# A change to a kernel

A Trainium2 kernel in raw Bass. Each change is traced through the code before it is run; then its result is given, and at the end why.

## The inputs

From the reference program:

~~~python
D_MODEL = 1024
BATCH = 1
SEQ = 256
DEPTH = 2
HEAD_DIM = 64
BRANCH_WIDTH = 256
N_BRANCH = 4
SB_HEADS = 4
Q_BLOCK = 128
S5_GROUPS = 16
S5_GROUP_CH = 16
S5_STATE = 64
S5_WIDTH = S5_GROUPS * S5_GROUP_CH
GLA_HEADS = 4
GLA_DK = 32
GLA_DV = 64
GLA_GATE_RANK = 16
GLA_GATE_NORM = 16.0
GLA_CHUNK = 64
DSA_HEADS = 4
DSA_PATTERNS = ((128, 1), (512, 4), (2048, 16))
DSA_BLOCK = 128
ROPE_THETA = 10000.0
D_FF = 2816
RMS_EPS = 1e-6
IN_SPLITS = (
    3 * SB_HEADS * HEAD_DIM,
    S5_WIDTH,
    GLA_HEADS * GLA_DK,
    GLA_HEADS * GLA_DK,
    GLA_HEADS * GLA_DV,
    GLA_HEADS * GLA_DV,
    GLA_GATE_RANK,
    3 * DSA_HEADS * HEAD_DIM,
    N_BRANCH * D_MODEL,
)
IN_WIDTH = sum(IN_SPLITS)
kernel_name = "hybrid_gated_four_mixer_macaron"
~~~

The reference program's inputs, by name, type and shape:

~~~text
x: float32 [1, 256, 1024]
ffn1_norm: float32 [2, 1024]
ffn1_w_in: float32 [2, 1024, 5632]
ffn1_w_out: float32 [2, 2816, 1024]
mix_norm: float32 [2, 1024]
w_in: float32 [2, 1024, 6672]
s5_lam_re: float32 [2, 16, 64]
s5_lam_im: float32 [2, 16, 64]
s5_log_step: float32 [2, 16]
s5_b_re: float32 [2, 16, 64, 16]
s5_b_im: float32 [2, 16, 64, 16]
s5_c_re: float32 [2, 16, 16, 64]
s5_c_im: float32 [2, 16, 16, 64]
s5_d: float32 [2, 16, 16]
s5_w_glu: float32 [2, 256, 512]
gla_w_gate: float32 [2, 16, 128]
gla_b_gate: float32 [2, 128]
gla_norm: float32 [2, 256]
dsa_q_norm: float32 [2, 64]
dsa_k_norm: float32 [2, 64]
w_branch: float32 [2, 4, 256, 1024]
w_out: float32 [2, 1024, 1024]
ffn2_norm: float32 [2, 1024]
ffn2_w_in: float32 [2, 1024, 5632]
ffn2_w_out: float32 [2, 2816, 1024]
~~~

## The kernel

This version passes the check below. Parts that the changes do not touch are left out, as marked.

~~~python
import math
from contextlib import ExitStack
import numpy as np
import concourse.bass as bass
from concourse import mybir
F32 = mybir.dt.float32
F32R = mybir.dt.float32r
ACT = mybir.ActivationFunctionType
ALU = mybir.AluOpType
AX = mybir.AxisListType
P = 128
LAYERS = 2
T = 256
D = 1024
KT = D // P
# ... lines 16 to 18 left out
HEADS = 4
EPS = 1e-6
BLK = 2048
HALF = BLK // 2
QUARTER = BLK // 4
RING = 3
FFN_BLOCKS = FT + FT // 2
SEQ = ["s5u", "sbq", "sbk", "gqk", "dq", "dk", (0, 1), "sbv", "gv", (0, 0), "dv", "gr", (1, 0), (1, 1),
       (0, 2), (0, 3), (1, 2), (1, 3), (2, 0), (2, 1), (2, 2), (2, 3),
       (3, 0), "out0", (3, 1), "out1", (3, 2), "out2", (3, 3), "out3"]
NSEQ = len(SEQ)
# ... lines 30 to 32 left out
PER_LAYER = 2 * FFN_BLOCKS + MIX_BLOCKS
assert PER_LAYER % RING == 0 and FFN_BLOCKS % RING == 0 and MIX_BLOCKS % RING == 0
NATURAL = {"dq", "dk", "sbv", "dv", "gv"}
SLOT = {name: m for m, name in enumerate(SEQ)}
GATES = [x for x in SEQ if isinstance(x, tuple)]
NGATE = len(GATES)
def is_gate(m):
    return isinstance(SEQ[m], tuple)
def is_branch(m):
    return m in (SLOT["out0"], SLOT["out1"], SLOT["out2"], SLOT["out3"])
# ... lines 43 to 48 stand in the diff
def bank_of(m):
    return EVACUATED.index(m) % 2
# ... lines 51 to 63 stand in the diff
ATT = T + P
# ... lines 65 to 68 left out
ST = STATES // P
# ... lines 70 to 88 left out
class PER:
    w_hi = 2 * PER_LAYER
    w_lo = 2 * PER_LAYER
# ... lines 92 to 107 left out
    evac_v = len(EVACUATED) - len(NATURAL)
# ... lines 109 to 113 left out
    s5_tab = 1
    s5_r = 1
    s5_rden = 1
    s5_coef = 1
# ... lines 118 to 120 left out
    s5_scan = ST // 2
    s5_state = ST
# ... lines 123 to 125 left out
    s5_gelu = 1
# ... lines 127 to 136 stand in the diff
    gg = 1
    gg_evac = 1
    gla_z = 1
    gla_ln = 1
    gla_zread = 1
    gla_mid = 1
# ... lines 143 to 149 stand in the diff
    gla_ss = 1
# ... lines 151 to 159 left out
    dsa_s = HEADS
    dsa_max = 2
    dsa_r = 2
    rope_tab = 1
# ... lines 164 to 170 stand in the diff
    b_lo = 4
    pb_half = 4
    gated = 8
# ... lines 174 to 181 stand in the diff
TWO_PI = 2 * math.pi
# ... lines 183 to 187 left out
class Steps:
    def __init__(self, eng, sem, layer, per):
        self.eng, self.sem, self.layer, self.per, self.n = eng, sem, layer, per, 0
    def mark(self, ins):
        ins.then_inc(self.sem, 1)
        self.n += 1
        return self.n
    def wait(self, n):
        self.eng.wait_ge(self.sem, self.layer * self.per + n)
    def link(self, ins):
        self.wait(self.mark(ins))
def build(nc, x_in, stream, params_in, const_in, out):
    ctx = ExitStack()
    with ctx:
        def sb(name, shape, dt=F32):
            return ctx.enter_context(nc.sbuf_tensor(name, shape, dt))
        def sem(name):
            return ctx.enter_context(nc.semaphore(name))
        raw = sb("raw", [P, RING, BLK])
        w_hi = sb("w_hi_t", [P, RING, BLK], F32R)
        w_lo = sb("w_lo_t", [P, RING, BLK], F32R)
# ... lines 209 to 211 left out
        G = sb("G", [P, 4, KT, T])
# ... lines 213 to 218 left out
        attA = sb("attA", [P, HEADS, ATT])
        attB = sb("attB", [P, HEADS, ATT])
# ... lines 221 to 238 left out
        gq = attB[:, :, :].rearrange("p h c -> p (h c)")[:, 4 * T:5 * T]
# ... lines 240 to 254 left out
        mix_hi = [(h_hi if dt < 2 else u_hi)[:, dt, :] for dt in range(KT)]
# ... lines 256 to 262 stand in the diff
        ropeX = yb[:, :, :, :].rearrange("p a b t -> p (a b t)").rearrange("p (t h d) -> p t h d", t=2, h=8)
# ... lines 264 to 269 left out
        banks = ctx.enter_context(nc.psum_tensor("banks", [P, 8, 512], F32))
# ... lines 271 to 273 left out
        s.w_lo = sem("w_lo")
# ... lines 275 to 304 left out
        s.evac_v = sem("evac_v")
# ... lines 306 to 310 left out
        s.s5_tab = sem("s5_tab")
        s.s5_r = sem("s5_r")
        s.s5_rden = sem("s5_rden")
        s.s5_coef = sem("s5_coef")
# ... lines 315 to 317 left out
        s.s5_scan = sem("s5_scan")
        s.s5_state = sem("s5_state")
# ... lines 320 to 325 left out
        s.sb_z = sem("sb_z")
        s.sb_ln = sem("sb_ln")
        s.sb_sp = sem("sb_sp")
        s.sb_acc = sem("sb_acc")
        s.sb_exp = sem("sb_exp")
        s.sb_w = sem("sb_w")
# ... lines 332 to 335 left out
        s.gla_z = sem("gla_z")
        s.gla_ln = sem("gla_ln")
        s.gla_zread = sem("gla_zread")
# ... lines 339 to 342 left out
        s.gla_attm = sem("gla_attm")
# ... lines 344 to 360 left out
        s.dsa_exp = sem("dsa_exp")
# ... lines 362 to 367 stand in the diff
        s.b_lo = sem("b_lo")
# ... lines 369 to 383 left out
        def c(name, rows=P):
            a, n = CONST[name]
            return cst[0:rows, a:a + n]
        def p_(name):
            a, n = PARAM[name]
            return prm[:, a:a + n]
        eps_c, half_pi_c, one_c = (c("scalars")[:, i:i + 1] for i in range(3))
        block = ctx.enter_context(nc.Block())
        @block.sync
        def _(sp):
# ... lines 394 to 412 left out
            for n in range(2):
                sp.wait_ge(s.w_lo, 2 * RING + 2 + 2 * n)
                load(RING + n, n)
            sp.dma_start(prm[:, NGAIN:NPARAM], params_in[0][:, NGAIN:NPARAM]).then_inc(s_params, 16)
            sp.wait_ge(s.w_lo, 2 * RING + 6)
            load(RING + 2, 2)
            sp.dma_start(cst[:, NFIRST:NCONST], const_in[:, NFIRST:NCONST]).then_inc(s_rest, 16)
            for layer in range(LAYERS):
                def next_three(n0):
                    for slot in range(RING):
                        sp.wait_ge(s.w_lo, layer * PER.w_lo + 2 * n0 + 2 * slot + 2)
# ... lines 424 to 440 left out
        def _(pe):
# ... lines 442 to 452 left out
            def single(o, st, mv, start=True, stop=True):
                return pe.matmul(o, st, mv, start=start, stop=stop, skip_group_check=True)
# ... lines 455 to 457 left out
            for layer in range(LAYERS):
                def block_ready(b):
                    pe.wait_ge(s.w_lo, layer * PER.w_lo + 2 * b + 8)
                def in_part(b, slot, bank, where, kts, tiles=2):
                    for kt in kts:
                        for ct in range(tiles):
                            last = kt == KT - 1 and ct == tiles - 1
                            three(banks[:, bank, ct * T:(ct + 1) * T], w(slot, kt * 256 + ct * P, P),
                                  act_tiles(kt, where=where), kt == 0 and ct == 0, last, s.w_used if last else None)
                def in_block(b, slot, bank, where=0, tiles=2):
                    block_ready(b)
                    in_part(b, slot, bank, where, range(KT), tiles)
# ... lines 470 to 489 left out
                def very_first_three(bank):
# ... lines 491 to 497 left out
                    for j in range(3):
                        for q in (2, 3):
# ... lines 500 to 502 left out
                            else:
                                pe.wait_ge(s.w_lo, 2 * RING + 2 * j + 2)
# ... lines 505 to 519 left out
                def sum_squares(norm):
# ... lines 521 to 523 left out
                    if 3 * layer + norm in BY_ROW:
                        single(banks[:, 3, 0:T], c("neg_ones"), squares[0][:, 0, :]).then_inc(s.ss, 1)
# ... lines 526 to 539 left out
                def ffn(f, b0):
# ... lines 541 to 553 left out
                        very_first_three(4)
# ... lines 555 to 561 stand in the diff
                        pe.wait_ge(s.h_ab, layer * PER.h_ab + FT * f + 2 * i - 1)
                        wide_block(b0 + 3 * i - 1, (b0 + 2) % 3, 4, f)
                        out_block(i - 1, b0 + 3 * i, b0 % 3, False)
# ... lines 565 to 572 left out
                def mixer():
                    b0 = FFN_BLOCKS
# ... lines 575 to 585 left out
                    def s5_in(pairs):
                        pair = pairs[0]
                        if pair == 0:
# ... lines 589 to 598 stand in the diff
                                a = PARAM["s5_b"][0] + (part * 2 + i // 4) * P
                                bank = (4 if i // 2 == 1 else 6) + i % 2
                                ins = single(banks[:, bank, part * T:(part + 1) * T], prm[q:q + 32, a:a + P],
                                             s5u[q:q + 32, i // 4, :], part == 0, True)
                        ins.then_inc(s.s5_p, 1)
# ... lines 604 to 610 stand in the diff
                                q = 32 * (i % 4)
                                o = banks[q:q + 32, 3, half * T:(half + 1) * T]
                                ins = single(o, s5c[:, part, i, :], st_of[i // 2][:, i % 2, part, :],
                                             part == 0 and half == 0, part == 1)
                        ins.then_inc(s.s5_y, 1)
                    def sb_scores():
                        pe.wait_ge(s.evac_v, layer * PER.evac_v + NTH[SLOT["sbk"]])
                        pe.wait_ge(s.s5_rot, layer * PER.s5_rot + 2)
                        pe.wait_ge(s.gg_evac, layer * PER.gg_evac + 1)
# ... lines 620 to 626 stand in the diff
                        single(banks[:, bank, T:ATT], c("neg_suffix"), attA[:, h, T:ATT], False, True) \
# ... lines 628 to 634 stand in the diff
                            for jt in range(1 if i < 4 else 2):
                                col = GC * i if jt == 0 else T + GC * i - P
                                for h in range(HEADS):
# ... lines 638 to 641 left out
                    def dsa_scores():
# ... lines 643 to 645 left out
                        for h in range(HEADS):
                            bank = banks[:, DSA_BANK[h], :]
                            single(bank[:, 0:P], hd(dqT, h, 0, P), hd(dkT, h, 0, P))
                            single(bank[:, P:ATT], hd(dqT, h, P, P), hd(dkT, h, 0, T), False).then_inc(s.dsa_s, 1)
                    def dsa_turn(h):
# ... lines 651 to 654 left out
                        ins.then_inc(s.dsa_pt, 1)
                    def gate_channels():
                        pe.wait_ge(s.gg_w, layer * PER.gg_w + 1)
                        for half in range(2):
                            for j in range(4):
                                kt = 4 * half + j
                                a = PARAM["w_gg"][0] + 16 * kt
                                ins = single(banks[32 * j:32 * j + 32, 2, T:2 * T], prm[:, a:a + 32], hT[:, kt, :],
                                             half == 0, half == 1)
                        ins.then_inc(s.gg, 1)
                    def pieces(m):
                        if m == 1:
# ... lines 667 to 677 stand in the diff
                            pe.wait_ge(s.evac_a, layer * PER.evac_a + NTH[SLOT["sbv"]])
# ... lines 679 to 685 stand in the diff
                        if m == 14:
                            pe.wait_ge(s.gla_sq, layer * PER.gla_sq + 1)
                            single(banks[:, 4, :], c("head_ones"), gn[:, 1, :]).then_inc(s.gla_ss, 1)
                            pe.wait_ge(s.dsa_rope, layer * PER.dsa_rope + 1)
                            pe.wait_ge(s.s5_rot, layer * PER.s5_rot + ST // 2)
                            for side in range(2):
                                for pair in range(2):
                                    for tt in range(2):
                                        ins = pe.transpose(
                                            banks[:, 6 + side, pair * T + tt * P:pair * T + (tt + 1) * P],
                                            dqk[:, tt, 4 * side + 2 * pair:4 * side + 2 * pair + 2, :]
                                            .rearrange("p h d -> p (h d)"), c("ident"))
# ... lines 698 to 709 stand in the diff
                            pe.wait_ge(s.gla_v, layer * PER.gla_v + 1)
# ... lines 711 to 737 left out
                    for m in range(NSEQ):
# ... lines 739 to 745 left out
                        if m >= 2:
                            prev = EVACUATED[EVACUATED.index(m) - 2]
                            if BY_ACT[prev]:
                                pe.wait_ge(s.evac_a, layer * PER.evac_a + NTH[prev])
                            else:
                                pe.wait_ge(s.evac_v, layer * PER.evac_v + NTH[prev])
# ... lines 752 to 767 left out
                    pe.wait_ge(s.evac_v, layer * PER.evac_v + PER.evac_v)
# ... lines 769 to 787 left out
        def _(act):
# ... lines 789 to 849 left out
            for layer in range(LAYERS):
# ... lines 851 to 859 left out
                def hidden_hi(f, j, buf, k=None, slot=None, hi=h_hi):
# ... lines 861 to 863 left out
                    act.activation(hi[:, buf, :], hf[:, buf, :], ACT.Copy).then_inc(s.h_hi, 1)
                def first_root(n):
# ... lines 866 to 868 left out
                    act.activation(U[:, 5, :], U[:, 5, :], ACT.Exp, scale=-0.5).then_inc(s.y0_row, 1)
                def ffn(f):
# ... lines 871 to 890 left out
                    if f == 0:
                        act.wait_ge(s_params, (layer + 1) * 16)
                        act.activation(s5n[:, 0, :], p_("log_step"), ACT.Exp).then_inc(s.s5_exp, 1)
# ... lines 894 to 904 left out
                    if f == 0:
# ... lines 906 to 910 left out
                        act.activation(s5n[:, 2, :], s5n[:, 1, :], ACT.Exp).then_inc(s.s5_r, 1)
# ... lines 912 to 935 left out
# ... lines 936 to 955 stand in the diff
                def evacuate(m):
                    bank = banks[:, bank_of(m), :]
                    name = SEQ[m]
                    act.wait_ge(s.w_used, layer * PER.w_used + FFN_BLOCKS + m + 1 + RING)
                    act.wait_ge(s.rstd, BY_COLUMN.index(3 * layer + 1) + 1)
                    for tt in range(2):
# ... lines 962 to 966 left out
                        ins = act.activation(dst, bank[:, tt * BW:(tt + 1) * BW], ACT.Copy,
# ... lines 968 to 986 stand in the diff
                            act.activation(kd[:, at:at + n], gB[:, 0, 0:n], ACT.Exp, scale=-1.0 / 16,
                                           bias=gmid[:, 0, i:i + 1])
# ... lines 989 to 995 stand in the diff
                        act.wait_ge(s.dsa_ms, layer * PER.dsa_ms + 1)
                        own.link(act.activation(dms[:, 2, :], dms[:, 1, :], ACT.Ln))
                        act.activation(dms[:, 2, :], dms[:, 2, :], ACT.Exp, scale=-0.5).then_inc(s.dsa_y0, 1)
# ... lines 999 to 1001 left out
                    if m == 13:
                        act.wait_ge(s.gla_o, layer * PER.gla_o + 1)
                        act.activation(gn[:, 0, :], banks[:, 2, :], ACT.Copy).then_inc(s.gla_oc, 1)
                        act.activation(gn[:, 1, :], banks[:, 2, :], ACT.Square).then_inc(s.gla_sq, 1)
                        act.wait_ge(s.evac_v, layer * PER.evac_v + NTH[SLOT["gr"]])
                        act.activation(gn[:, 2, :], gr[:, :, :].rearrange("p a t -> p (a t)"), ACT.Tanh, scale=0.5) \
                            .then_inc(s.gla_tanh, 1)
                    if m == 14:
                        act.wait_ge(s.dsa_t, layer * PER.dsa_t + 1)
                        act.activation(dqT, banks[:, 6, :], ACT.Copy, scale=0.125).then_inc(s.dsa_qk, 1)
                        act.activation(dkT, banks[:, 7, :], ACT.Copy).then_inc(s.dsa_qk, 1)
# ... lines 1013 to 1021 left out
                    if m == 15:
# ... lines 1023 to 1033 stand in the diff
                    if m == 20:
# ... lines 1035 to 1037 left out
                        act.activation(s5g[:, 1, :], banks[:, 5, :], ACT.Tanh, scale=0.25).then_inc(s.s5_sig, 1)
# ... lines 1039 to 1042 left out
                def dilated_weights(h0):
                    act.wait_ge(s.dsa_r, layer * PER.dsa_r + h0 // 2 + 1)
# ... lines 1045 to 1048 left out
                def mixed_hi(dt):
                    act.wait_ge(s.mixed, layer * PER.mixed + dt + 1)
                    if dt == 2:
                        act.wait_ge(s.w_used, layer * PER.w_used + FFN_BLOCKS + SLOT[LAST_OF_U] + 1 + RING)
                    act.activation(mix_hi[dt], U[:, dt, :], ACT.Copy, scale=0.5).then_inc(s.m_hi, 1)
                def mixer():
                    k0 = FFN_BLOCKS // RING
                    for m in range(NSEQ):
                        if BY_ACT[m]:
                            evacuate(m)
                        if is_branch(m):
# ... lines 1060 to 1064 left out
                                mixed_hi(dt)
# ... lines 1066 to 1075 stand in the diff
                    for o in range(len(OUT_TILES) - 1):
                        m = NSEQ + o
# ... lines 1078 to 1089 left out
        def _(dve):
            dve.sem_inc(s.w_lo, 2 * RING)
            def half_rest(layer, k, slot, half):
                a = half * HALF
                dve.wait_ge(s.w_hi, layer * PER.w_hi + 2 * (k * RING + slot) + half + 1)
                dve.tensor_tensor(w_lo[:, slot, a:a + HALF], raw[:, slot, a:a + HALF],
                                  w_hi[:, slot, a:a + HALF].bitcast(F32), ALU.subtract) \
                    .then_inc(s.w_lo, 2 if one_tile(k, slot) else 1)
            def rest_of_weights(layer, k, slot):
                half_rest(layer, k, slot, 0)
                if not one_tile(k, slot):
                    half_rest(layer, k, slot, 1)
            def split_pair(stage, name, q, where=0):
                dve.wait_ge(s.u_hi, 4 * stage + q + 1)
                for kt in (2 * q, 2 * q + 1):
                    ins = dve.scalar_tensor_tensor(out=in_lo[where][:, kt, :], in0=hT[:, kt, :],
# ... lines 1106 to 1109 left out
            def add_squares(done):
# ... lines 1111 to 1121 left out
                one = squares[0][:, 0, :]
                dve.tensor_tensor(one, one, squares[0][:, 1, :], ALU.add).then_inc(s.sq_sum, 1)
            dve.wait_ge(s_gain, 16)
            def first_u(n):
# ... lines 1126 to 1128 left out
                for kt in range(a, b):
                    if kt >= 2 and kt % 2 == 0:
                        dve.wait_ge(s.u_hi, kt // 2 + 1)
                    ins = dve.scalar_tensor_tensor(out=u_lo[:, kt, :], in0=hT[:, kt, :],
# ... lines 1133 to 1169 left out
            for layer in range(LAYERS):
# ... lines 1171 to 1219 left out
                def scale(f, j, buf, k, slot, bank=None):
# ... lines 1221 to 1242 left out
                def ffn(f):
# ... lines 1244 to 1292 left out
                    def residual(q):
                        if q < 3:
                            dve.wait_ge(s.ffn_acc, layer * PER.ffn_acc + 3 * f + q + 1)
                        else:
                            dve.wait_ge(s.w_used, layer * PER.w_used + RING * (k0 + FT // 2 - 1) + 2 + 1 + RING)
                        dve.scalar_tensor_tensor(out=hT[:, 2 * q:2 * q + 2, :].rearrange("p a t -> p (a t)"),
                                                 in0=banks[:, q, :], scalar=0.5,
                                                 in1=hT[:, 2 * q:2 * q + 2, :].rearrange("p a t -> p (a t)"),
                                                 op0=ALU.mult, op1=ALU.add).then_inc(s.res, 1)
# ... lines 1302 to 1304 left out
                    if last:
                        for q in range(4):
                            residual(q)
                        return
                    rest_of_weights(layer, k0 + i + 1, 0)
# ... lines 1310 to 1324 stand in the diff
                    dve.wait_ge(s.s5_p, layer * PER.s5_p + max(1, pair))
# ... lines 1326 to 1332 stand in the diff
                    wide = lambda r: r[:, i:i + 2, :].unsqueeze(2).to_broadcast([P, 2, 2, T])
                    dve.tensor_tensor(x[:, :, 0, :, :], bank, wide(rotC), ALU.mult)
                    dve.tensor_tensor(x[:, :, 1, :, :], bank, wide(rotS), ALU.mult).then_inc(s.s5_rot, 1)
                def s5_add(pair):
                    dve.wait_ge(s.s5_rot, layer * PER.s5_rot + pair + 1)
                    x = s5x_of[pair]
                    re, im = x[:, :, 0, 0, :], x[:, :, 0, 1, :]
                    dve.tensor_tensor(re, re, x[:, :, 1, 1, :], ALU.add)
                    dve.tensor_tensor(im, im, x[:, :, 1, 0, :], ALU.subtract).then_inc(s.s5_x, 1)
                def s5_scan(pair):
                    dve.wait_ge(s.s5_x, layer * PER.s5_x + pair + 1)
                    x = s5x_of[pair]
                    for i in (2 * pair, 2 * pair + 1):
                        decay = s5n[:, 2, i:i + 1].to_broadcast([P, T])
                        for part in range(2):
                            ins = dve.tensor_tensor_scan(x[:, i % 2, 1, part, :], decay, x[:, i % 2, 0, part, :],
                                                         0.0, ALU.mult, ALU.add)
                    ins.then_inc(s.s5_scan, 1)
# ... lines 1351 to 1355 left out
                def dilated_softmax(h):
                    two = slice(h, h + 2)
# ... lines 1358 to 1365 left out
                def dilated_factors(h):
                    two = slice(h, h + 2)
# ... lines 1368 to 1407 stand in the diff
                        own.link(dve.tensor_tensor_scan(gB[:, 0, :], one_c.to_broadcast([P, T]), gB[:, 1, :], 0.0,
                                                        ALU.mult, ALU.add))
# ... lines 1410 to 1415 stand in the diff
                        far = kd[:, 4 * P:6 * T].rearrange("p (i t) -> p i t", i=4)
                        k = gqk[:, 1, :].unsqueeze(1).to_broadcast([P, 4, T])
                        dve.scalar_tensor_tensor(out=near, in0=near, scalar=GLA_MOST, in1=k[:, :, 0:P],
                                                 op0=ALU.min, op1=ALU.mult)
                        own.link(dve.tensor_scalar(gq[:, :], gq[:, :], GLA_MOST, float(32 ** -0.5), ALU.min, ALU.mult))
                        dve.tensor_tensor(gq[:, :], gq[:, :], gqk[:, 0, :], ALU.mult).then_inc(s.gla_kq, 1)
                        dve.scalar_tensor_tensor(out=far, in0=far, scalar=GLA_MOST, in1=k, op0=ALU.min, op1=ALU.mult) \
# ... lines 1423 to 1430 stand in the diff
                        flat = dqk[:, :, :, :].rearrange("p t h d -> p (t h) d")
                        own.link(dve.tensor_tensor(flat, flat, dms[:, 4, :].unsqueeze(2).to_broadcast([P, 16, 64]),
                                                   ALU.mult))
                    if m == 12:
# ... lines 1435 to 1443 left out
                        own.wait(n)
# ... lines 1445 to 1447 left out
                        own.wait(n)
# ... lines 1449 to 1462 left out
                    if m == 18:
# ... lines 1464 to 1468 left out
                        own.wait(n)
# ... lines 1470 to 1484 left out
                    if m == 19:
# ... lines 1486 to 1490 left out
                        for k in range(2):
                            ins = dve.scalar_tensor_tensor(
# ... lines 1493 to 1499 left out
                    if m == 1:
                        s5_times(0), s5_times(1)
                    if m == 2:
# ... lines 1503 to 1513 stand in the diff
                        dve.wait_ge(s.pb_half, layer * PER.pb_half + q + 1)
                        dve.wait_ge(s.tanh, layer * PER.tanh + TANH_OF[q])
                    else:
                        dve.wait_ge(s.w_used, layer * PER.w_used + FFN_BLOCKS + SLOT[f"out{q}"] + 1 + RING)
# ... lines 1518 to 1529 left out
                def evacuate(m):
# ... lines 1531 to 1533 left out
                    if is_gate(m):
                        q, branch = SEQ[m]
                        if branch >= 2:
                            dve.wait_ge(s.s5_state, layer * PER.s5_state + 2 * q + 2)
# ... lines 1538 to 1541 left out
                    dve.scalar_tensor_tensor(out=dst, in0=bank, scalar=factor,
                                             in1=rstd_row[:, :].unsqueeze(1).to_broadcast([P, n, T]),
                                             op0=ALU.mult, op1=ALU.mult).then_inc(s.evac_v, 1)
                def mixer():
                    k0 = FFN_BLOCKS // RING
                    dve.wait_ge(s_rest, 16)
                    for m in range(NSEQ):
# ... lines 1549 to 1559 left out
                        if SEQ[m] == (0, 0):
                            dve.wait_ge(s.s5_state, layer * PER.s5_state + 4)
                        if not BY_ACT[m]:
# ... lines 1563 to 1568 stand in the diff
                            mixed_lo(1)
# ... lines 1570 to 1572 left out
                    for o, tiles in enumerate(OUT_TILES):
# ... lines 1574 to 1582 left out
                        if tiles[-1] % 2 == 1:
                            split_pair(layer * 3 + 2, "g_ffn2", q, where=1)
                    add_squares(layer * 3 + 2)
# ... lines 1586 to 1594 stand in the diff
                ffn(0)
# ... lines 1596 to 1603 left out
        def _(pool):
            pool.memset(attB[:, 0, 0:T], 0.0).then_inc(s.warm, 1)
            pool.wait_ge(s_const, 16)
            for layer in range(LAYERS):
# ... lines 1608 to 1613 left out
                one, zero, minus_half, three_halves = (const(i) for i in (2, 3, 4, 5))
# ... lines 1615 to 1625 left out
                def rotations():
# ... lines 1627 to 1633 left out
                    while w < T:
                        n = min(ST, T // w)
                        for a in range(0, ST, n):
# ... lines 1637 to 1647 left out
                            if 2 * w == T and a + n == ST:
                                pool.tensor_tensor(rotS[new], ta, tb, ALU.add).then_inc(s.s5_tab, 1)
# ... lines 1650 to 1741 left out
    put("strict", np.tile(r[:, None] < r[None, :], (1, 2)))
# ... lines 1743 to 1750 left out
    both = lambda a, b: np.concatenate([a, b], 1).reshape(2, P, 64).transpose(1, 0, 2)
# ... lines 1752 to 1769 left out
    for layer in range(LAYERS):
# ... lines 1771 to 1792 left out
def _params(i):
    k = np.zeros((LAYERS + 1, P, NPARAM), np.float32)
    for layer in range(LAYERS):
# ... lines 1796 to 1803 left out
        put("b_gate", tiles(i["gla_b_gate"][layer]))
# ... lines 1805 to 1809 left out
        gate = np.zeros((4, 32, P), np.float32)
# ... lines 1811 to 1842 left out
~~~

## The check

Each version is built for the chip and then run in the instruction-level simulator with its race detector on. The run must end, and the outputs must be finite and agree with the reference within bounds. A version can fail by a data race, a semaphore race, a deadlock, NaN or inf, wrong values, a read of memory that it has not written, or a refusal by the build. The simulator fills memory that was never written with NaN and refuses most reads of bytes that still belong to an earlier tile. The race detector takes semaphore waits and drains, with what follows from them, as order. Queue order serves between TensorE's matmuls and transposes, except in the row-tile case below; on another engine it does not order a compute instruction's write after an earlier compute instruction's read, whatever the distance. It also counts as data races, when nothing orders them, two engines on one PSUM bank and 32-partition quadrant, reads included; two matmuls from different row tiles of one tiling mode into one bank and quadrant; and two Pool instructions in which different Q7 cores both read or both write the same 16 partitions, the cores being counted from each operand's start partition. A wait on an engine's compute instruction covers its earlier compute instructions. Most reads of SBUF or PSUM bytes last written under another tensor's name are refused, padding included.

## Change 1, to the kernel above

~~~diff
--- before.py
+++ after.py
@@ -43,6 +43,11 @@
 BY_ACT = [SEQ[m] in NATURAL for m in range(NSEQ)]
 NTH = [sum(BY_ACT[i] == BY_ACT[m] and not is_branch(i) for i in range(m + 1)) for m in range(NSEQ)]
 EVACUATED = [m for m in range(NSEQ) if not is_branch(m)]
+TANH_AT = {m: [SEQ[m]] for m in range(NSEQ) if is_gate(m)}
+for later, earlier in [(12, (6, 9)), (17, (15, 16))]:
+    TANH_AT[later] = [SEQ[m] for m in earlier] + TANH_AT[later]
+    for m in earlier:
+        del TANH_AT[m]
 TANH_OF = [1 + max(GATES.index((q, n)) for n in range(4)) for q in range(4)]
 def norm_bank(norm):
     return 7 if norm == 1 else 3
@@ -51,13 +56,13 @@
 SB_BANK = (4, 5, 2, 3)
 DSA_BANK = (6, 7, 4, 5)
 STRAIGHT = [(j, q) for j in range(2) for q in range(4)]
-SS_AFTER, ROW_AFTER = (4, 3, 4), 5
+SS_AFTER, ROW_AFTER = (4, 4, 4), 6
 BY_ROW = [n for n in range(3 * LAYERS) if n % 3 != 1 and n > 0]
 BY_COLUMN = [n for n in range(3 * LAYERS) if n not in BY_ROW]
 SQ_ADDS = [sum(3 if i in BY_ROW else 2 for i in range(n)) for n in range(3 * LAYERS)]
 FIRST_U = [(0, 1), (1, 2), (2, 4), (4, 8)]
 FIRST_W = [(0, 0, 1), (0, 1, 2), (1, 0, 2), (2, 0, 2), (0, 2, 4), (1, 2, 4), (2, 2, 4)]
-S5_IN = {1: (0, 1), 7: (2,), 13: (3,)}
+S5_IN = {1: (0, 1), 3: (2,), 13: (3,)}
 S5_OUT = {11: 0, 18: 1}
 LAST_OF_U = (3, 3)
 MIXED_AT = [((0,), (1,)), ((), ()), ((), ()), ((2, 3, 4, 5), (6, 7))]
@@ -127,10 +132,10 @@
     s5_glu = 1
     s5_sig = 1
     sb_z = HEADS
-    sb_ln = HEADS
-    sb_sp = HEADS
+    sb_ln = 2
+    sb_sp = 2
     sb_acc = HEADS
-    sb_exp = HEADS
+    sb_exp = 2
     sb_w = HEADS
     sb_o = 1
     gg_w = 1
@@ -143,7 +148,7 @@
     gla_exp = 1
     gla_kq = 2
     gla_att = 1
-    gla_attm = HEADS
+    gla_attm = 2
     gla_o = 1
     gla_oc = 1
     gla_sq = 1
@@ -164,7 +169,8 @@
     dsa_exp = HEADS
     dsa_p = HEADS
     dsa_pt = HEADS
-    dsa_pte = HEADS
+    dsa_pte = 2
+    dsa_pte_v = 2
     dsa_o = 1
     y = 2
     b_hi = 4
@@ -174,8 +180,8 @@
     mixed = 8
     m_hi = 8
     m_lo = 8
-    dve = 40
-    act = 13
+    dve = 38
+    act = 9
     pool = 236
 class Signals:
     pass
@@ -256,7 +262,6 @@
         mix_lo = [(h_lo if dt < 2 else u_lo)[:, dt, :] for dt in range(KT)]
         sbq, sbk = sbqk[:, 0, :, :], sbqk[:, 1, :, :]
         gv, gr = sbqk[:, 0, :, :], sbqk[:, 1, :, :]
-        sbt = G[:, 1, 4:7, :].rearrange("p a t -> p (a t)").rearrange("p (h c) -> p h c", h=2)
         gB = U[:, 6:8, :]
         kd = U[:, 0:6, :].rearrange("p a t -> p (a t)")
         gn = U[:, :, :].rearrange("p (k a) t -> p k (a t)", k=4)
@@ -362,6 +367,7 @@
         s.dsa_p = sem("dsa_p")
         s.dsa_pt = sem("dsa_pt")
         s.dsa_pte = sem("dsa_pte")
+        s.dsa_pte_v = sem("dsa_pte_v")
         s.dsa_o = sem("dsa_o")
         s.y = sem("y")
         s.b_hi = sem("b_hi")
@@ -555,7 +561,12 @@
                     else:
                         first_two(b0, 4, 2 * f, f)
                         in_block(b0 + 2, (b0 + 2) % 3, 6, where=f)
-                    in_block(b0 + 3, b0 % 3, 7, where=f)
+                    if layer == 0 and f == 0:
+                        for half in range(2):
+                            pe.wait_ge(s.w_lo, 4 * RING + half + 1)
+                            in_part(3, 0, 7, 0, range(4 * half, 4 * half + 4))
+                    else:
+                        in_block(b0 + 3, b0 % 3, 7, where=f)
                     pe.wait_ge(s.row_read, layer * PER.row_read + 2 * f + 1)
                     out_block(0, b0 + 4, (b0 + 1) % 3, False)
                     with pe.Fori(2, FT // 2 - 1) as i:
@@ -589,10 +600,8 @@
                             pe.wait_ge(s.evac_v, layer * PER.evac_v + NTH[SLOT["s5u"]])
                         else:
                             pe.wait_ge(s.s5_rot, layer * PER.s5_rot + pair)
-                        if pair == 2:
-                            pe.wait_ge(s.gla_zread, layer * PER.gla_zread + 1)
                         if pair == 3:
-                            pe.wait_ge(s.gla_attm, layer * PER.gla_attm + HEADS)
+                            pe.wait_ge(s.gla_attm, layer * PER.gla_attm + 2)
                         for part in range(2):
                             for i in range(2 * pair, 2 * pair + 2 * len(pairs)):
                                 q = 32 * (i % 4)
@@ -604,7 +613,7 @@
                     def s5_out(half):
                         pe.wait_ge(s.s5_state, layer * PER.s5_state + 4 * half + 4)
                         if half == 0:
-                            pe.wait_ge(s.sb_exp, layer * PER.sb_exp + HEADS)
+                            pe.wait_ge(s.sb_exp, layer * PER.sb_exp + 2)
                             pe.wait_ge(s.s5_coef, layer * PER.s5_coef + 1)
                         for part in range(2):
                             for i in range(4 * half, 4 * half + 4):
@@ -620,7 +629,7 @@
                         for h in range(HEADS):
                             scores(SB_BANK[h], sbk, sbq, h).then_inc(s.sb_z, 1)
                     def sb_suffix(h):
-                        pe.wait_ge(s.sb_sp, layer * PER.sb_sp + h + 1)
+                        pe.wait_ge(s.sb_sp, layer * PER.sb_sp + h // 2 + 1)
                         bank = SB_BANK[h]
                         single(banks[:, bank, 0:T], c("neg_suffix"), attA[:, h, 0:T], False, False)
                         single(banks[:, bank, P:T], c("neg_ones"), attA[:, h, T:ATT], False, False)
@@ -628,7 +637,7 @@
                             .then_inc(s.sb_acc, 1)
                     def gla_scores():
                         pe.wait_ge(s.gla_kq, layer * PER.gla_kq + 2)
-                        pe.wait_ge(s.sb_exp, layer * PER.sb_exp + HEADS)
+                        pe.wait_ge(s.sb_exp, layer * PER.sb_exp + 2)
                         pe.wait_ge(s.s5_rot, layer * PER.s5_rot + 3)
                         for i in range(NGC):
                             at = P * i if i < 4 else P * 4 + T * (i - 4)
@@ -667,11 +676,12 @@
                             gate_channels()
                         if m == 3:
                             sb_scores()
-                            single(banks[:, 7, 0:T], p_("w_gate"), gq[:, :]).then_inc(s.gla_z, 1)
+                            for tt in range(2):
+                                ins = single(banks[:, 2 + tt, ATT:512], p_("w_gate"), gq[:, tt * P:(tt + 1) * P], False)
+                            ins.then_inc(s.gla_z, 1)
                         if m == 7:
-                            sb_suffix(0), sb_suffix(1)
-                        if m == 9:
-                            sb_suffix(2), sb_suffix(3)
+                            for h in range(HEADS):
+                                sb_suffix(h)
                         if m == 11:
                             pe.wait_ge(s.gla_zread, layer * PER.gla_zread + 1)
                             pe.wait_ge(s.sb_w, layer * PER.sb_w + HEADS)
@@ -679,7 +689,7 @@
                             attend(2, sbv, attA).then_inc(s.sb_o, 1)
                             gla_scores()
                         if m == 13:
-                            pe.wait_ge(s.gla_attm, layer * PER.gla_attm + HEADS)
+                            pe.wait_ge(s.gla_attm, layer * PER.gla_attm + 2)
                             pe.wait_ge(s.evac_a, layer * PER.evac_a + NTH[SLOT["gv"]])
                             pe.wait_ge(s.b_lo, layer * PER.b_lo + 1)
                             attend(2, gv, attA).then_inc(s.gla_o, 1)
@@ -698,12 +708,13 @@
                             ins.then_inc(s.dsa_t, 1)
                         if m == 15:
                             dsa_scores()
-                        if m == 18:
+                        if m == 19:
                             for h in range(HEADS):
                                 dsa_turn(h)
                         if m == 20:
                             pe.wait_ge(s.s5_inner, layer * PER.s5_inner + 1)
-                            pe.wait_ge(s.dsa_pte, layer * PER.dsa_pte + HEADS)
+                            pe.wait_ge(s.dsa_pte, layer * PER.dsa_pte + 2)
+                            pe.wait_ge(s.dsa_pte_v, layer * PER.dsa_pte_v + 2)
                             pe.wait_ge(s.evac_a, layer * PER.evac_a + NTH[SLOT["dv"]])
                             attend(3, dv, attB).then_inc(s.dsa_o, 1)
                             pe.wait_ge(s.s5_gelu, layer * PER.s5_gelu + 1)
@@ -936,20 +947,8 @@
                     square_pair(stage, 2)
                     square_pair(stage, 3)
                     round_weights(layer, k0 + i + 1, 2)
-                def softplus_parts(h0):
-                    for h in (h0, h0 + 1):
-                        act.wait_ge(s.sb_z, layer * PER.sb_z + h + 1)
-                        if h >= 2:
-                            act.wait_ge(s.sb_sp, layer * PER.sb_sp + h - 1)
-                    marks = [own.mark(act.activation(sbt[:, h % 2, :], banks[:, SB_BANK[h], 0:ATT], ACT.Abs))
-                             for h in (h0, h0 + 1)]
-                    for h in (h0, h0 + 1):
-                        own.wait(marks[h % 2])
-                        marks[h % 2] = own.mark(act.activation(sbt[:, h % 2, :], sbt[:, h % 2, :], ACT.Exp, scale=-1.0))
-                    for h in (h0, h0 + 1):
-                        own.wait(marks[h % 2])
-                        act.activation(sbt[:, h % 2, :], sbt[:, h % 2, :], ACT.Ln, bias=one_c) \
-                            .then_inc(s.sb_ln, 1)
+                def scored(h):
+                    return banks[:, SB_BANK[h]:SB_BANK[h] + 2, 0:ATT]
                 def branch_hi(n, y, scale):
                     act.activation(b_hi[:, n, :, :].rearrange("p a t -> p (a t)"), y, ACT.Copy, scale=scale) \
                         .then_inc(s.b_hi, 1)
@@ -968,19 +967,29 @@
                                              scale=rstd[:, tt:tt + 1])
                     ins.then_inc(s.evac_a, 1)
                 def pieces(m):
-                    if m in (4, 7):
-                        softplus_parts(0 if m == 4 else 2)
-                    if m in (7, 9):
-                        for h in (0, 1) if m == 7 else (2, 3):
-                            act.wait_ge(s.sb_acc, layer * PER.sb_acc + h + 1)
-                            act.activation(attA[:, h, :], banks[:, SB_BANK[h], 0:ATT], ACT.Exp) \
-                                .then_inc(s.sb_exp, 1)
                     if m == 3:
+                        act.wait_ge(s.sb_z, layer * PER.sb_z + HEADS)
+                        act.wait_ge(s.s5_tab, layer * PER.s5_tab + 1)
+                        act.wait_ge(s.s5_coef, layer * PER.s5_coef + 1)
+                        own.mark(act.activation(attA[:, 0:2, :], scored(0), ACT.Abs))
                         act.wait_ge(s.gla_z, layer * PER.gla_z + 1)
-                        own.link(act.activation(gB[:, 0, :], banks[:, 7, 0:T], ACT.Abs, bias=p_("b_gate")))
-                        own.link(act.activation(gB[:, 0, :], gB[:, 0, :], ACT.Exp, scale=-1.0))
+                        own.mark(act.activation(attA[:, 2:4, :], scored(2), ACT.Abs))
+                        gz = gB[:, 0, :].rearrange("p (c t) -> p c t", c=2)
+                        own.link(act.activation(gz, banks[:, 2:4, ATT:512], ACT.Abs, bias=p_("b_gate")))
+                        own.mark(act.activation(gB[:, 0, :], gB[:, 0, :], ACT.Exp, scale=-1.0))
+                        for h in (0, 2):
+                            n = own.mark(act.activation(attA[:, h:h + 2, :], attA[:, h:h + 2, :], ACT.Exp, scale=-1.0))
+                        own.wait(n)
+                    if m == 4:
                         act.activation(gB[:, 0, :], gB[:, 0, :], ACT.Ln, bias=one_c).then_inc(s.gla_ln, 1)
-                    if m == 5:
+                        for h in (0, 2):
+                            act.activation(attA[:, h:h + 2, :], attA[:, h:h + 2, :], ACT.Ln, bias=one_c) \
+                                .then_inc(s.sb_ln, 1)
+                    if m == 7:
+                        for h in (0, 2):
+                            act.wait_ge(s.sb_acc, layer * PER.sb_acc + h + 2)
+                            act.activation(attA[:, h:h + 2, :], scored(h), ACT.Exp).then_inc(s.sb_exp, 1)
+                    if m == 6:
                         act.wait_ge(s.gla_mid, layer * PER.gla_mid + 1)
                         for i in range(NGC):
                             at, n = (P * i, P) if i < 4 else (P * 4 + T * (i - 4), T)
@@ -989,7 +998,7 @@
                             ins = act.activation(gq[:, GC * i:GC * i + GC], gB[:, 0, GC * i:GC * i + GC], ACT.Exp,
                                                  scale=1.0 / 16, bias=gmid[:, 1, i:i + 1])
                         ins.then_inc(s.gla_exp, 1)
-                    if m == 6:
+                    if m == 5:
                         act.wait_ge(s.evac_a, layer * PER.evac_a + NTH[SLOT["dk"]])
                         act.activation(ropeX, dqk[:, :, :, :], ACT.Square).then_inc(s.dsa_sq, 1)
                     if m == 8:
@@ -1023,11 +1032,6 @@
                         act.wait_ge(s.gla_v, layer * PER.gla_v + 1)
                         own.link(act.activation(gn[:, 3, :], gn[:, 1, :], ACT.Ln))
                         act.activation(gn[:, 3, :], gn[:, 3, :], ACT.Exp, scale=-0.5).then_inc(s.gla_y0, 1)
-                    if m == 18:
-                        for h in range(HEADS):
-                            act.wait_ge(s.dsa_pt, layer * PER.dsa_pt + h + 1)
-                            act.activation(attB[:, h, :], banks[:, DSA_BANK[h], 0:ATT], ACT.Copy) \
-                                .then_inc(s.dsa_pte, 1)
                     if m == 19:
                         act.wait_ge(s.s5_inner, layer * PER.s5_inner + 1)
                         act.activation(s5g[:, 1, :], s5g[:, 1, :], ACT.Tanh).then_inc(s.s5_tanh, 1)
@@ -1066,10 +1070,15 @@
                             continue
                         if m == 17:
                             dilated_weights(2)
+                        if m == 19:
+                            for h in (0, 2):
+                                act.wait_ge(s.dsa_pt, layer * PER.dsa_pt + h + 1)
+                                act.activation(attB[:, h, :], banks[:, DSA_BANK[h], 0:ATT], ACT.Copy) \
+                                    .then_inc(s.dsa_pte, 1)
                         round_weights(layer, k0 + m // RING + 1, m % RING)
-                        if is_gate(m):
-                            q, n = SEQ[m]
-                            act.wait_ge(s.evac_v, layer * PER.evac_v + NTH[m])
+                        for gate in TANH_AT.get(m, ()):
+                            q, n = gate
+                            act.wait_ge(s.evac_v, layer * PER.evac_v + NTH[SLOT[gate]])
                             x = G[:, n, 2 * q:2 * q + 2, :]
                             act.activation(x, x, ACT.Tanh).then_inc(s.tanh, 1)
                         pieces(m)
@@ -1310,15 +1319,14 @@
                     if f == 1:
                         dve.wait_ge(s_params, (layer + 2) * 16)
                     residual(0)
-                    half_rest(layer, k0 + i + 1, 1, 0)
+                    residual(1)
                     split(0)
-                    residual(1)
-                    half_rest(layer, k0 + i + 1, 1, 1)
                     residual(2)
                     split(1)
                     residual(3)
                     split(2)
                     split(3)
+                    rest_of_weights(layer, k0 + i + 1, 1)
                     add_squares(layer * 3 + (1 if f == 0 else 3))
                     rest_of_weights(layer, k0 + i + 1, 2)
                 def s5_times(pair):
@@ -1326,7 +1334,7 @@
                     if pair == 0:
                         dve.wait_ge(s.s5_tab, layer * PER.s5_tab + 1)
                     if pair >= 2:
-                        dve.wait_ge(s.s5_state, layer * PER.s5_state + 2 * pair)
+                        dve.wait_ge(s.s5_state, layer * PER.s5_state + (2 if pair == 2 else 6))
                     i, x = 2 * pair, s5x_of[pair]
                     bank = banks[:, 4:6, :] if pair == 1 else banks[:, 6:8, :]
                     bank = bank.rearrange("p i (c t) -> p i c t", c=2)
@@ -1368,40 +1376,28 @@
                     dve.wait_ge(s.dsa_exp, layer * PER.dsa_exp + h + 2)
                     dve.reciprocal(dmx[:, two, 4:6], dmx[:, two, 2:4]).then_inc(s.dsa_r, 1)
                 def diagonal(x):
-                    return x.rearrange("p (c q) -> p c q", q=P)[:, 0:3:2, :]
+                    return x.rearrange("p h (c q) -> p h c q", q=P)[:, :, 0:3:2, :]
+                strict = c("strict").rearrange("p (c q) -> p c q", q=P).unsqueeze(1).to_broadcast([P, 2, 2, P])
                 def gla_mask(h):
                     dve.wait_ge(s.gla_att, layer * PER.gla_att + 1)
-                    dve.scalar_tensor_tensor(out=attA[:, h, :], in0=banks[:, 4 + h, 0:ATT], scalar=3e38,
-                                             in1=c("causal"), op0=ALU.min, op1=ALU.mult).then_inc(s.gla_attm, 1)
+                    causal = c("causal").unsqueeze(1).to_broadcast([P, 2, ATT])
+                    dve.scalar_tensor_tensor(out=attA[:, h:h + 2, :], in0=banks[:, 4 + h:6 + h, 0:ATT], scalar=3e38,
+                                             in1=causal, op0=ALU.min, op1=ALU.mult).then_inc(s.gla_attm, 1)
                 def pieces(m):
                     if m == 1:
                         dve.wait_ge(s.gg, layer * PER.gg + 1)
                         dve.wait_ge(s.s5_tab, layer * PER.s5_tab + 1)
                         dve.tensor_tensor(gq[:, :], banks[:, 2, T:2 * T], rstd_row[:, :], ALU.mult) \
                             .then_inc(s.gg_evac, 1)
-                    if m in (5, 8):
-                        for h in (0, 1) if m == 5 else (2, 3):
-                            dve.wait_ge(s.sb_ln, layer * PER.sb_ln + h + 1)
-                            own.link(dve.scalar_tensor_tensor(out=attA[:, h, :], in0=banks[:, SB_BANK[h], 0:ATT],
-                                                              scalar=0.0, in1=sbt[:, h % 2, :], op0=ALU.max,
-                                                              op1=ALU.add))
-                            dve.tensor_tensor(diagonal(attA[:, h, :]), diagonal(attA[:, h, :]), c("strict").rearrange("p (c q) -> p c q", q=P),
-                                              ALU.mult).then_inc(s.sb_sp, 1)
-                    if m in (8, 10):
-                        for h in (0, 1) if m == 8 else (2, 3):
-                            dve.wait_ge(s.sb_exp, layer * PER.sb_exp + h + 1)
-                            dve.scalar_tensor_tensor(out=diagonal(attA[:, h, :]), in0=diagonal(attA[:, h, :]),
-                                                     scalar=3e38, in1=c("strict").rearrange("p (c q) -> p c q", q=P), op0=ALU.min,
-                                                     op1=ALU.mult).then_inc(s.sb_w, 1)
                     if m == 7:
                         dve.wait_ge(s.dsa_sq, layer * PER.dsa_sq + 1)
                         own.link(dve.tensor_reduce(dms[:, 0, :], ropeX.rearrange("p t h d -> p (t h) d"),
                                                    AX.X, ALU.add))
                         dve.tensor_scalar(dms[:, 1, :], dms[:, 0, :], 1.0 / 64, EPS, ALU.mult, ALU.add) \
                             .then_inc(s.dsa_ms, 1)
-                    if m == 4:
+                    if m == 5:
                         dve.wait_ge(s.gla_ln, layer * PER.gla_ln + 1)
-                        dve.tensor_scalar(gB[:, 1, :], banks[:, 7, 0:T], p_("b_gate"), 0.0, ALU.add, ALU.min) \
+                        dve.tensor_scalar(gB[:, 1, :].rearrange("p (c t) -> p c t", c=2), banks[:, 2:4, ATT:512], p_("b_gate"), 0.0, ALU.add, ALU.min) \
                             .then_inc(s.gla_zread, 1)
                         dve.wait_ge(s.gla_zread, layer * PER.gla_zread + 1)
                         own.link(dve.tensor_tensor(gB[:, 1, :], gB[:, 1, :], gB[:, 0, :], ALU.subtract))
@@ -1410,6 +1406,19 @@
                         mid = gB[:, 0, :].rearrange("p (i t) -> p i t", i=NGC)[:, :, GC // 2 - 1]
                         dve.tensor_scalar(gmid[:, 0, :], mid, 1.0 / 16, None, ALU.mult)
                         dve.tensor_scalar(gmid[:, 1, :], mid, -1.0 / 16, None, ALU.mult).then_inc(s.gla_mid, 1)
+                    if m in (5, 6):
+                        h = 0 if m == 5 else 2
+                        two = attA[:, h:h + 2, :]
+                        dve.wait_ge(s.sb_ln, layer * PER.sb_ln + m - 4)
+                        own.link(dve.scalar_tensor_tensor(out=two, in0=banks[:, SB_BANK[h]:SB_BANK[h] + 2, 0:ATT],
+                                                          scalar=0.0, in1=two, op0=ALU.max, op1=ALU.add))
+                        dve.tensor_tensor(diagonal(two), diagonal(two), strict, ALU.mult).then_inc(s.sb_sp, 1)
+                    if m == 10:
+                        for h in range(HEADS):
+                            one = attA[:, h, :].rearrange("p (c q) -> p c q", q=P)[:, 0:3:2, :]
+                            dve.wait_ge(s.sb_exp, layer * PER.sb_exp + h // 2 + 1)
+                            dve.scalar_tensor_tensor(out=one, in0=one, scalar=3e38, in1=strict[:, 0, :, :],
+                                                     op0=ALU.min, op1=ALU.mult).then_inc(s.sb_w, 1)
                     if m == 9:
                         dve.wait_ge(s.gla_exp, layer * PER.gla_exp + 1)
                         near = kd[:, 0:4 * P].rearrange("p (i t) -> p i t", i=4)
@@ -1423,8 +1432,7 @@
                             .then_inc(s.gla_kq, 1)
                     if m == 11:
                         dve.wait_ge(s.sb_o, layer * PER.sb_o + 1)
-                        for h in range(HEADS):
-                            gla_mask(h)
+                        gla_mask(0), gla_mask(2)
                         branch_lo(0, 0, banks[:, 2, :], 1.0)
                         dve.wait_ge(s.dsa_y0, layer * PER.dsa_y0 + 1)
                         newton(dms[:, 1, :], dms[:, 2, :], dms[:, 3, :], dms[:, 4, :])
@@ -1503,11 +1511,14 @@
                         s5_add(0), s5_add(1)
                     if m == 3:
                         s5_scan(0), s5_scan(1)
-                    if m in (8, 13):
-                        pair = 2 if m == 8 else 3
-                        s5_times(pair), s5_add(pair)
-                    if m in (9, 14):
-                        s5_scan(2 if m == 9 else 3)
+                    if m == 7:
+                        s5_times(2)
+                    if m == 8:
+                        s5_add(2), s5_scan(2)
+                    if m == 13:
+                        s5_times(3), s5_add(3)
+                    if m == 14:
+                        s5_scan(3)
                 def gate(dt):
                     q = dt // 2
                     if dt % 2 == 0:
@@ -1563,6 +1574,10 @@
                             evacuate(m)
                         if m == 17:
                             dilated_factors(2)
+                        if m == 19:
+                            for h in (1, 3):
+                                dve.wait_ge(s.dsa_pt, layer * PER.dsa_pt + h + 1)
+                                dve.tensor_copy(attB[:, h, :], banks[:, DSA_BANK[h], 0:ATT]).then_inc(s.dsa_pte_v, 1)
                         rest_of_weights(layer, k0 + m // RING + 1, m % RING)
                         if m == SLOT["out0"] + 1:
                             mixed_lo(0)
@@ -1586,9 +1601,8 @@
                     rest_of_weights(layer, (FFN_BLOCKS + MIX_BLOCKS) // RING, 2)
                 if layer == 0:
                     norm_sum(0)
-                    half_rest(0, 1, 0, 0)
                     norm_root(0)
-                    half_rest(0, 1, 0, 1)
+                    rest_of_weights(0, 1, 0)
                     norm_copy(0)
                 else:
                     norm_row(0)
~~~

### Trace

**1. Hunks in order.**
- `TANH_AT`: gate tanh of m=6, 9 moves to 12; of 15, 16 to 17.
- `SS_AFTER`, `ROW_AFTER` shift; `S5_IN` pair 2 moves from m=7 to m=3.
- `PER`: `sb_ln`, `sb_sp`, `sb_exp`, `gla_attm`, `dsa_pte` become 2; new `dsa_pte_v`; `dve` 38, `act` 9.
- `sbt` removed.
- PE `ffn`: block 3 split in halves, waits on `w_lo`.
- PE `s5_in`: `gla_zread` wait removed.
- PE waits on `sb_exp`, `sb_sp`, `gla_attm` rescaled.
- PE `gla_z` matmul moves from bank 7 to banks 2, 3, columns 384:512, `start=False`; `sb_suffix` all at m=7.
- `dsa_turn` at m=19; m=20 waits `dsa_pte`, `dsa_pte_v`.
- ACT: softplus in place in `attA`; `gla_exp` at m=6, `ropeX` at m=5; `attB` copies split ACT/DVE.
- DVE `ffn`: residual and weight order.
- DVE `s5_times(2)` waits `s5_state` 2.
- DVE pieces: paired heads; `gla_zread` at m=5; S5 pair 2 at m=7, 8.
- DVE prologue: `rest_of_weights(0, 1, 0)` after `norm_root`.

**2. Counts.** ACT marks: removed 2×(2+2)=8 and 2 at m=3, added 2+1+1+2=6. That gives 13−10+6=9, which agrees. DVE marks: removed 4 links, added 2, 40−2=38, which agrees. `sb_ln`, `sb_sp`, `sb_exp`, `gla_attm`, `dsa_pte` and `dsa_pte_v` each get two increments per layer. `sb_w` gets four. `dve.wait_ge(s.sb_ln, ... + m - 4)` gives 1 and 2. Tanh order under `TANH_AT` is 6, 9, 12, 13, 14, 15, 16, 17, the order of `GATES`, so `TANH_OF` still holds.

**3. Split block 3.** `w_lo` starts at 6. `block_ready(3)` waits 14. The new waits are 13 and 14, one per `half_rest`. kt 0..3 read `w(0, kt*256+…)` up to column 1023, which is the first `HALF`. The start flag stays on kt 0, and `w_used` stays on kt 7. This closes.

**4. `gla_z` with `start=False`.** The Trainium skill, PSUM — Partial Sum Buffer, states that `first_mm` clears the written-bits over the whole bank on the quadrants written, and that a matmul without it overwrites where the bit is clear. `sb_scores` writes banks 2 and 3 just before. Its counterpart `dsa_scores` starts the bank and fills 0:ATT. The body of `scores` is left out. On that pattern columns 384:512 are clear and get overwritten. `gq` is covered by `pe.wait_ge(s.gg_evac…)`. Later `sb_suffix` adds only in 0:ATT.

**5. Banks 2, 3, 4, 5, two engines at once?**
- ACT reads banks 4, 5 after `sb_z` 4, and banks 2, 3 after `gla_z` 1.
- DVE m=5 reads banks 2, 3 after `gla_ln`, which follows all ACT Abs reads.
- DVE reads 4, 5 after `sb_ln` 1, and 2, 3 after `sb_ln` 2.
- PE `sb_suffix(2)` waits `sb_sp` 2, a DVE m=6 instruction that covers the `gla_zread` read.
- ACT m=7, h=0 waits `sb_acc` 2 while PE writes banks 2, 3, which are other banks. h=2 waits 4.

No shared bank stays unordered here.

**6. Banks 6, 7 for pair 2 at m=3.** PE waits `s5_rot` 2, after DVE's reads in `s5_times(0)`. DVE reads at m=7 after `s5_p` 2: increments are m=1 →1 and m=3 →2. The next printed writer is `gla_scores`, which waits `s5_rot` 3. The removed `gla_zread` wait guarded bank 7, which `gla_z` no longer uses.

**7. ACT in-place chain.** The link on `gz` covers both Abs. `own.wait(n)` covers all three Exp before the Ln at m=4. The new first write of `attA` waits `s5_tab` and `s5_coef`. The aliases of `attA` are left out. At m=7 the Exp overwrites `attA` heads h, h+1 after `sb_acc` h+2, so after PE's reads. At m=6 `gq` is overwritten after `gla_mid`, then `gla_ln`, then `gla_z`, so after PE's read of `gq`.

**8. `s5_times(2)` waits `s5_state` 2 instead of 4.** The question is whether pair 2's `x` aliases pair 0's or pair 1's. Pair 3 waits 6, meaning pair 2 is consumed. The old value was `2*pair`. For pair 2 the value 2 suffices only if `s5x_of[2]` does not share with pair 1. `s5x_of` is left out, so this cannot be closed. With `sbt` gone, `G[:, 1, 4:7]` is no longer a constraint. `s5_add(2)` waits `s5_rot` 3 and `s5_scan(2)` waits `s5_x` 3, which order the same-engine reads.

**9. Deadlock around m=3 to 7.**
- PE m=3 needs `evac_v` of `sbk` (DVE m=2), `s5_rot` 2 (m=1) and `gg_evac` (m=1).
- ACT m=3 needs those plus Pool's `s5_tab` and `s5_coef`.
- DVE m=5 needs ACT m=4. ACT m=6 needs DVE m=5.
- PE m=7 needs DVE m=6, which needs ACT m=4.
- DVE m=7 needs ACT m=5.
- DVE m=10 needs ACT m=7, and DVE m=9 needs ACT m=6.

Every arrow points backward in m. The producer of `s5_coef` is left out.

**10. m=19 copies.** ACT and DVE wait `dsa_pt` before their own weight step at m=19. PE's `pieces(19)` needs block 19 at most, and its weights were prepared at m=16. The ring step at m prepares block m+3, so no cycle forms. ACT reads banks 6 and 4, DVE reads 7 and 5, while PE writes the next head's bank. These are all distinct. Each copy overwrites `attB[:, h]` after `dsa_pt` h+1, so after that head's transposes. PE m=20 waits both counts of 2. That covers banks 4 and 5 for the following writes, including bank 5 read by `s5_sig`.

**11. Legality of new operands.**
- `gla_mask` and the softplus `scalar_tensor_tensor` now have partition plus two free dims, with one PSUM input each. `causal` is broadcast with step 0, and the kernel already uses that form for `rstd_row`.
- `diagonal(two)` has three free dims in `tensor_tensor`. The Trainium skill, DVE: scalar operands, raw-bit mode, write accounting and state across instructions, names a layout of three 3-D patterns for it.
- The `sb_w` step stays per head with two free dims.
- Two-bank reads: the Trainium skill, Advanced Engine Details and Errata, states that trn2 reads several PSUM banks in one instruction.

**12. Neighbours on DVE.** At m=5 the softplus `own.link` precedes the diagonal multiply. `gla_mask` overwrites `attA` after `sb_o`, so after PE's `attend`, which itself waited `sb_w` 4. In `ffn`, `residual(1)` now precedes `split(0)`. The waits inside `split` are left out, as is the use of `SS_AFTER` and `ROW_AFTER`. Delayed tanh at m=12 and 17 writes `G` in place after `evac_v` of its own gate. The printed reader `gate` waits `tanh`.

**13. Weighing.** Counts agree, and no printed access lacks an ordering wait. The riskiest new access is the `gla_z` matmul in banks 2, 3 beside the scores. It is closed by ACT's `act.wait_ge(s.gla_z…)` and PE's `pe.wait_ge(s.sb_sp, … h // 2 + 1)`. The residual risk is a data race through unseen aliases (step 8, `attA`, `ropeX`). The forecast is a pass.

Verdict before the run: it passes the check (chance of passing: 62 in 100).

### Result

The version passed the check. It also gave the right result on a Trainium2 chip.

## Why change 1 passed

A near version failed with a data race:

~~~text
PsumBankConflict: PSUM bank conflict (core 0): Activation READ(banks) and the earlier PE WRITE(banks) both use PSUM bank 2, partitions 0-31, and nothing orders them: the earlier instruction is PE instruction #1531 and engine Activation is only synchronized with PE instructions through #1530.
Prior Instruction I-1112 :  PE Matmult out=[dt.float32@banks_set+1408:[[4096, 128], [1, 128]]] in=[dt.float32@attB_set+1024:[[1536, 128], [1, 128]], dt.float32@prm_set+181:[[2501, 128], [1, 128]]] start_tensor_calc=False stop_tensor_calc=True tile_size=(128, 128) tile_position=(0, 0) 
[cut]
~~~

From that version to this one:

~~~diff
--- before.py
+++ after.py
@@ -972,7 +972,7 @@
                         act.wait_ge(s.s5_tab, layer * PER.s5_tab + 1)
                         act.wait_ge(s.s5_coef, layer * PER.s5_coef + 1)
-                        for h in (0, 2):
-                            own.mark(act.activation(attA[:, h:h + 2, :], scored(h), ACT.Abs))
+                        own.mark(act.activation(attA[:, 0:2, :], scored(0), ACT.Abs))
                         act.wait_ge(s.gla_z, layer * PER.gla_z + 1)
+                        own.mark(act.activation(attA[:, 2:4, :], scored(2), ACT.Abs))
                         gz = gB[:, 0, :].rearrange("p (c t) -> p c t", c=2)
                         own.link(act.activation(gz, banks[:, 2:4, ATT:512], ACT.Abs, bias=p_("b_gate")))
~~~

The change moves the `gla_z` matmuls into `banks[:, 2 + tt, ATT:512]`, the banks that `SB_BANK = (4, 5, 2, 3)` gives to heads 2 and 3. PE issues them after `sb_scores()`, so `sb_z` reaching `HEADS` says nothing about them.

The Trainium skill, PSUM — Partial Sum Buffer, states that two engines on one bank and quadrant collide even at disjoint columns. The message applies the same rule.

In the near version both Abs reads, `scored(0)` and `scored(2)`, stood before `act.wait_ge(s.gla_z, layer * PER.gla_z + 1)`. The message names the PE side. I-1112 writes `banks_set+1408`, which is 2×512+384: bank 2, column `ATT`. It reads `attB_set+1024`, which is `gq` at `4 * T`, with `start_tensor_calc=False`. That is the `tt` = 0 matmul. Activation was synchronized only through #1530, likely the last score matmul that raises `sb_z`. The Activation instruction is cut from the message; by the repair it is the `scored(2)` Abs, reading columns 0:384 of banks 2 and 3, since that is the only read the repair moves and `scored(0)` reads banks 4 and 5.

This version puts `own.mark(act.activation(attA[:, 2:4, :], scored(2), ACT.Abs))` after the `gla_z` wait. That increment sits on the `tt` = 1 matmul and covers `tt` = 0. Only `scored(0)`, banks 4 and 5, stays ahead, where `gla_z` writes nothing. In the original kernel `gla_z` used bank 7, so `sb_z` sufficed. The near version on a chip: not run.

The trace in hindsight. Step 5 decided it: "banks 2, 3 after `gla_z` 1"; step 13 named that wait.

Step 8's "Pair 3 waits 6, meaning pair 2 is consumed" is an inference and not shown false: the producer of `s5_state` is left out, but the printed `s5_out` waits `4 * half + 4` before it reads states `4 * half` to `4 * half + 3`, which fits a count of two per pair. Step 9 is false in "Every arrow points backward in m": ACT m=3 waits on `sb_z` and `gla_z` from PE m=3, the same m.

Steps 4, 7, 8, 9 and 12 rested on left-out lines (`scores`, `attA` aliases, `s5x_of`, `s5_coef`, `split`). The pass settles those for the check as a whole: step 4 concerns values and step 9 a deadlock, not only races. The message confirms step 4's `start=False` flag and column 384, not that the written-bits there are clear.

To carry over. When a matmul output moves into spare columns of a PSUM bank that another engine already reads, check that every read of that bank by another engine in the quadrants the matmul writes, at any column, either is waited for before the new matmul or stands after a wait that covers the new matmul too, not only the earlier writer.
